# A change to a kernel

A Trainium2 kernel in Tile. Each change is traced through the code before it is run; then its result is given, and at the end why.

## The inputs

From the reference program:

~~~python
D_MODEL = 1024
BATCH = 1
SEQ = 256
DEPTH = 2
GRID_W = 64
CTX_LEN = 256
MIX_WIDTH = 2 * D_MODEL
SSD_WIDTH = D_MODEL
SSD_HEAD_DIM = 64
SSD_HEADS = SSD_WIDTH // SSD_HEAD_DIM
SSD_GROUPS = 2
SSD_HPG = SSD_HEADS // SSD_GROUPS
SSD_STATE = 128
SSD_CHUNK = 128
CONV_K = 3
CONV_CH = SSD_WIDTH + 2 * SSD_GROUPS * SSD_STATE
GLA_HEADS = 4
GLA_V_WIDTH = MIX_WIDTH - SSD_WIDTH
GLA_K_WIDTH = GLA_V_WIDTH // 2
GLA_DK = GLA_K_WIDTH // GLA_HEADS
GLA_DV = GLA_V_WIDTH // GLA_HEADS
GLA_GATE_RANK = 16
GLA_GATE_NORM = 16.0
GLA_CHUNK = 64
D_FF = 4 * D_MODEL
EPS = 1e-6
IN_COLS = (2 * SSD_WIDTH + 2 * SSD_GROUPS * SSD_STATE + 2 * SSD_HEADS
           + 2 * GLA_K_WIDTH + 2 * GLA_V_WIDTH + 2 * GLA_GATE_RANK)
kernel_name = 'hybrid_ssd_gla_prefix_dit_block'
_drawn_inputs = setup_inputs
def setup_inputs(seed: int = 0) -> dict:
    key = jax.random.key(seed)
    ks = jax.random.split(key, 24)
    D = D_MODEL
    f32 = jnp.float32
    def nrm(k, shape, scale):
        return jax.random.normal(k, shape, f32) * scale
    dt0 = jnp.exp(jax.random.uniform(ks[10], (DEPTH, 2, SSD_HEADS), f32)
                  * (math.log(0.1) - math.log(0.001)) + math.log(0.001))
    return {
        'x': nrm(ks[0], (BATCH, SEQ, D), 1.0),
        'c': nrm(ks[1], (BATCH, D), 1.0),
        'ctx': nrm(ks[2], (BATCH, CTX_LEN, D), 1.0),
        'c_ctx': nrm(ks[3], (D,), 1.0),
        'w_ada': nrm(ks[4], (DEPTH, D, 6 * D), 0.5 * D ** -0.5),
        'b_ada': nrm(ks[5], (DEPTH, 6 * D), 0.02),
        'norm1_g': 1.0 + nrm(ks[6], (DEPTH, D), 0.02),
        'w_in': nrm(ks[7], (DEPTH, D, IN_COLS), D ** -0.5),
        'conv_w': nrm(ks[8], (DEPTH, CONV_K, CONV_K, CONV_CH), 1.0 / CONV_K),
        'conv_b': nrm(ks[9], (DEPTH, CONV_CH), 0.02),
        'dt_bias': dt0 + jnp.log(-jnp.expm1(-dt0)),
        'a_log': jnp.log(jax.random.uniform(ks[11], (DEPTH, 2, SSD_HEADS), f32, minval=1.0, maxval=16.0)),
        'd_skip': 1.0 + nrm(ks[12], (DEPTH, 2, SSD_HEADS), 0.02),
        'ssd_norm_g': 1.0 + nrm(ks[13], (DEPTH, SSD_WIDTH), 0.02),
        'gla_w2': nrm(ks[14], (DEPTH, 2, GLA_GATE_RANK, GLA_K_WIDTH), GLA_GATE_RANK ** -0.5),
        'gla_b2': nrm(ks[15], (DEPTH, 2, GLA_K_WIDTH), 0.02),
        'gla_norm_g': 1.0 + nrm(ks[16], (DEPTH, GLA_DV), 0.02),
        'w_out': nrm(ks[17], (DEPTH, MIX_WIDTH, D), MIX_WIDTH ** -0.5),
        'norm2_g': 1.0 + nrm(ks[18], (DEPTH, D), 0.02),
        'w_ff1': nrm(ks[19], (DEPTH, D, D_FF), D ** -0.5),
        'w_ff2': nrm(ks[20], (DEPTH, D_FF, D), D_FF ** -0.5),
        'final_norm_g': 1.0 + nrm(ks[21], (D,), 0.02),
    }
def setup_inputs(seed=0):
    import zlib
    import numpy as np
    out = dict(_drawn_inputs(seed))
    spreads = {}
    factors = {'norm1_g': 4.978,
     'conv_b': 26.261,
     'd_skip': 200.0,
     'ssd_norm_g': 52.018,
     'gla_b2': 8.0,
     'gla_norm_g': 26.95,
     'norm2_g': 12.348,
     'final_norm_g': 20.732}
    for name, (base, spread) in spreads.items():
        noise = np.random.default_rng([zlib.crc32(name.encode()), seed]).standard_normal(out[name].shape)
        drawn = base * np.exp(spread * noise) if base else spread * noise
        out[name] = __import__('jax').numpy.asarray(drawn.astype(out[name].dtype))
    for name, factor in factors.items():
        out[name] = (out[name] * factor).astype(out[name].dtype)
    return out
~~~

## The kernel

This version passes the check below. Parts that the changes do not touch are left out, as marked.

~~~python
from contextlib import ExitStack, nullcontext
import concourse.bass as bass
import concourse.tile as tile
from concourse import mybir
from concourse.masks import make_identity
from concourse._compat import with_exitstack
F32 = mybir.dt.float32
BF16 = mybir.dt.bfloat16
F32R = mybir.dt.float32r
I32 = mybir.dt.int32
AF = mybir.ActivationFunctionType
ALU = mybir.AluOpType
PSUM = bass.MemoryType.PSUM
P = 128
D = 1024
KD = D // P
T = 512
EPS = 1e-6
C_Z, C_X, C_B, C_C, C_DT, C_Q, C_K, C_V, C_R, C_GA = (
    0, 1024, 2048, 2304, 2560, 2592, 3104, 3616, 4640, 5664)
CFG = {'acts': [[0, 0], [0, 0]],
 'ahead': [[700, 2500], [400, 400], [400, 400], [400, 300]],
 'aprio': 0,
 'bufs': [4, 24, 6, 5, 3, 4, 1, 2, 2, 3],
 'fi': [0, 1],
 'first': [['A', 'A'], ['fr', 'fr'], ['A', 'A'], ['A', 'A']],
 'gap': [[[[0, 'A'], [1, 'A'], [2, 'A']], [[3, 'A']], [[4, 'bc']]],
         [[[18, 'A'], [19, 'A']], [[16, 'bc']], []], [[[20, 'A'], [21, 'A']], [[22, 'A']], [[23, 'A']]]],
 'lp': 2,
 'lprio': [0, 0, 0, 0],
 'nprio': [2500, 0],
 'order': [['v0', 'x00', 'e020', 'e09', 'e111', 'e17', 'e010', 'x01', 'e15', 'C0', 'e012', 'e08', 'e015',
            'e113', 'e013', 'sm', 'B0', 'e114', 'e19', 'e110', 'e017', 'e021', 'e022', 'sf0', 'cb0', 'wa0',
            'e011', 'e16', 'sb0', 'e019', 'wb0', 'e016', 'k0', 'e112', 'q0', 'g0', 'z0', 'B1', 'e115', 'hz0',
            'D01', 'T01', 'e023', 'D00', 'C1', 'T00', 'U00', 'x10', 'x11', 'oz00', 'A00', 'O00', 'U01',
            'oz03', 'A01', 'O01', 'e018', 'oz01', 'sf1', 'q1', 'oz02', 'k1', 'cb1', 'wa1', 'g1', 'r0', 'e18',
            'sb1', 'hr0', 'v1', 'wb1', 'e014', 'z1', 'D11', 'T11', 'D10', 'or01', 'T10', 'U10', 'U11', 'or00',
            'A11', 'A10', 'O11', 'e117', 'O10', 'r1', 'hz1', 'or02', 'oz12', 'oz10', 'or03', 'hr1', 'oz11',
            'or11', 'or10', 'or12', 'oz13', 'or13'],
           ['v0', 'sm', 'C0', 'x00', 'x01', 'B0', 'sb0', 'q0', 'g0', 'sf0', 'cb0', 'x10', 'k0', 'wa0', 'D01',
            'wb0', 'D00', 'T01', 'T00', 'U00', 'z0', 'k1', 'A00', 'U01', 'hz0', 'O00', 'g1', 'A01', 'B1',
            'O01', 'x11', 'C1', 'r0', 'sf1', 'q1', 'D11', 'oz00', 'oz01', 'cb1', 'hr0', 'wa1', 'oz02', 'oz03',
            'wb1', 'v1', 'sb1', 'D10', 'T11', 'T10', 'U10', 'A10', 'U11', 'z1', 'A11', 'O11', 'O10', 'or01',
            'or02', 'r1', 'or00', 'hz1', 'oz10', 'hr1', 'oz11', 'or10', 'or11', 'or12', 'oz12', 'or03',
            'or13', 'oz13']],
 'tanh': [{'r0': 0, 'r1': 1, 'x0': 1, 'x1': 0, 'z0': 1, 'z1': 1},
          {'r0': 0, 'r1': 0, 'x0': 0, 'x1': 1, 'z0': 1, 'z1': 0}],
 'up': [{'A00': 100,
         'B0': 30,
         'D00': -30,
         'D01': -100,
         'D10': 100,
         'O00': 30,
         'O01': 1000,
         'O10': 30,
         'T00': 100,
         'T01': 1000,
         'T10': 100,
         'U00': -100,
         'U01': 300,
         'U10': -30,
         'cb1': -100,
         'e013': 300,
         'e017': 300,
         'e019': 30,
         'e021': 300,
         'e08': -300,
         'e111': 300,
         'e117': 100,
         'e15': 300,
         'e16': -30,
         'e18': 100,
         'e19': -300,
         'hr1': 30,
         'hz1': 1000,
         'or01': 30,
         'or02': 100,
         'or03': 30,
         'or10': 100,
         'or12': 300,
         'or13': -100,
         'oz01': 100,
         'q1': -300,
         'sb1': 300,
         'x00': 1000,
         'x11': 30},
        {'A01': -30,
         'A11': 30,
         'B1': 30,
         'D10': 30,
         'D11': -100,
         'O00': 100,
         'O10': 300,
         'T00': 30,
         'T10': -30,
         'U10': -30,
         'cb0': 30,
         'cb1': -30,
         'g0': -30,
         'hr0': 30,
         'hz0': -30,
         'or00': -30,
         'oz10': 30,
         'oz11': -30,
         'oz13': -30,
         'r1': -30,
         'sb0': -30,
         'sb1': -100,
         'sf1': -100,
         'v0': 100,
         'wa1': -100,
         'wb0': 300,
         'z0': -100}],
 'wf': [0, 30, 30, 30]}
@with_exitstack
def hybrid_kernel(ctx, tc, x, c, ctx_in, c_ctx, w_ada, b_ada, norm1_g, w_in, conv_w, conv_b,
                  dt_bias, a_log, d_skip, ssd_norm_g, gla_w2, gla_b2, gla_norm_g, w_out,
                  norm2_g, w_ff1, w_ff2, final_norm_g, out):
    nc = tc.nc
    V, S, G, PE = nc.vector, nc.scalar, nc.gpsimd, nc.tensor
    cp = ctx.enter_context(tc.tile_pool(name="cp", bufs=1))
    wp = ctx.enter_context(tc.tile_pool(name="wp", bufs=3))
    mp = ctx.enter_context(tc.tile_pool(name="mp", bufs=1))
    acc = ctx.enter_context(tc.tile_pool(name="acc", bufs=4, space=PSUM))
    spp = ctx.enter_context(tc.tile_pool(name="spp", bufs=3, space=PSUM))
    fpp = ctx.enter_context(tc.tile_pool(name="fpp", bufs=1, space=PSUM))
    dp = ctx.enter_context(tc.tile_pool(name="dp", bufs=2, space=bass.MemoryType.DRAM))
    cfg = CFG
    ahead = [(0, 0)]
    uid = [0]
    NA, NT, NB, NS, NC, NR, NE, NH, NF, NP_ = cfg["bufs"]
    def nm(s):
        uid[0] += 1
        return f"{s}{uid[0]}"
    def mt(n="t", dt=F32):
        return mp.tile([P, T], dt, tag="t", bufs=NT, name=nm(n))
    def bt_(n="b"):
        return mp.tile([P, T], F32, tag="bc", bufs=NB, name=nm(n))
    def sc(n="s"):
        return mp.tile([P, T], F32, tag="s", bufs=NS, name=nm(n))
    def big(shape, n="A", dt=F32):
        return mp.tile(shape, dt, tag="A", bufs=NA, name=nm(n))
    def spt():
        return spp.tile([P, 512], F32, tag="sp", name=nm("sp"))
    def act_(o, i, f, **kw):
        return S.activation(o, i, f, **kw)
    ident = cp.tile([P, P], F32, name="ident")
    make_identity(nc, ident)
    ones = cp.tile([P, 1], F32, name="ones")
    V.memset(ones, 1.0)
    mhalf = cp.tile([P, 4], F32, name="mhalf")
    V.memset(mhalf, -0.5)
    mle_i = cp.tile([P, P], I32, name="mle_i")
    mge_i = cp.tile([P, P], I32, name="mge_i")
    mle = cp.tile([P, P], F32, name="mle")
    mge = cp.tile([P, P], F32, name="mge")
    for t_, sgn in ((mle_i, 1), (mle, 1), (mge_i, -1), (mge, -1)):
        G.memset(t_, 1)
        G.affine_select(t_, t_, pattern=[[sgn, P]], compare_op=ALU.is_ge, fill=0.0, base=0,
                        channel_multiplier=-sgn)
    m128 = cp.tile([P, 513], BF16, name="m128")
    m64 = cp.tile([P, 513], BF16, name="m64")
# ... lines 163 to 165 left out
    hT = cp.tile([P, KD, T], F32, name="hT")
    mods = [cp.tile([P, 48, 2], F32, name=f"mod{l}") for l in range(2)]
    gc1 = [cp.tile([P, KD, 2], F32, name=f"gc1_{l}") for l in range(2)]
    gc2 = [cp.tile([P, KD, 2], F32, name=f"gc2_{l}") for l in range(2)]
    cs = cp.tile([P, KD, 32], F32, name="cs")
    dtb = [cp.tile([48, 1], F32, name=f"dtb{l}") for l in range(2)]
    acol = [cp.tile([48, 1], F32, name=f"acol{l}") for l in range(2)]
    dsk = [cp.tile([P, 16], F32, name=f"dsk{l}") for l in range(2)]
    pA = cp.tile([P, P], F32, name="pA")
    pB = [cp.tile([P, 108], F32, name=f"pB{l}") for l in range(2)]
    pD = cp.tile([P, 84], F32, name="pD")
    ld = nc.scalar.dma_start
    def cols(dst, rows, n):
        ps = spt()
        PE.transpose(ps[:, 0:n], rows[0:n], ident[0:n, 0:n])
        V.tensor_copy(dst, ps[:, 0:n])
    def load_cond():
        V.memset(cs, 0.0)
        act_(cs[:, 0, :], cs[:, 0, :], AF.Tanh)
        r = sc("rc")
        ld(r[0:8, 0:P], c.rearrange("a (f p) -> (a f) p", p=P))
# ... lines 187 to 194 left out
        act_(ct, cc, AF.Tanh, scale=0.5)
        V.scalar_tensor_tensor(ct, ct, 1.0, cc, op0=ALU.add, op1=ALU.mult)
        for i in range(2):
            V.tensor_scalar_mul(cs[:, :, i], ct[:, 8 * i:8 * i + 8], 0.5)
        cols(pA, ra[:, 0:P], P)
    def load_tokens():
        xr = []
        ss = cp.tile([P, 4], F32, tag="ss", name=nm("ss"), bufs=3)
        junk = hT[:, 6:8, :].rearrange("p f t -> p (f t)")
        for src in (ctx_in, x):
            xt = big([P, 2, D], "xr")
            for i in range(2):
                nc.sync.dma_start(xt[:, i, :], src[0, i * P:(i + 1) * P, :])
                act_(junk, xt[:, i, :], AF.Square, accum_out=ss[:, len(xr):len(xr) + 1])
                xr.append(xt[:, i, :])
        y = rsqrt(ss, 4, 1.0 / D)
        for f in range(KD):
            ps = spt()
            for i in range(4):
                PE.transpose(ps[:, i * P:(i + 1) * P], xr[i][:, f * P:(f + 1) * P], ident)
            if f % 2:
                V.tensor_copy(hT[:, f, :], ps)
# ... lines 217 to 219 left out
    def load_params():
        r2 = sc("r2")
        nc.sync.dma_start(r2[0:24, 0:P], conv_b.rearrange("l (f p) -> (l f) p", p=P))
        nc.sync.dma_start(r2[24:40, 0:P], ssd_norm_g.rearrange("l (f p) -> (l f) p", p=P))
        nc.sync.dma_start(r2[40:56, 0:P], gla_b2.rearrange("l d (f p) -> (l d f) p", p=P))
        nc.sync.dma_start(r2[56:64, 0:P], final_norm_g.rearrange("(f p) -> f p", p=P))
        nc.sync.dma_start(r2[64:68, 0:P], gla_norm_g.rearrange("l (f p) -> (l f) p", p=P))
        rB = sc("rB")
        for l in range(2):
            nc.sync.dma_start(rB[0:108, l * P:(l + 1) * P], conv_w[l].rearrange("a b (f p) -> (a b f) p", p=P))
        dr = sc("dr")[:, 0:64].rearrange("p (a b c) -> p a b c", a=2, b=2)
        nc.sync.dma_start(dr, d_skip.unsqueeze(0).to_broadcast([P, 2, 2, 16]))
        for l in range(2):
            V.tensor_tensor(dsk[l], dr[:, l, 0, :], dr[:, l, 1, :], op=ALU.add)
            V.memset(dtb[l], 0.0)
            V.memset(acol[l], -1e4)
            for d in range(2):
                nc.sync.dma_start(dtb[l][32 * d:32 * d + 16], dt_bias[l, d].unsqueeze(1))
                nc.sync.dma_start(acol[l][32 * d:32 * d + 16], a_log[l, d].unsqueeze(1))
        cols(pD[:, 16:84], r2[:, 0:P], 68)
        V.tensor_scalar_mul(pD[:, 16:40], pD[:, 16:40], 0.5)
# ... lines 241 to 244 left out
    def bada(l, f):
        return pA[:, l * 48 + f:l * 48 + f + 1]
    cb_col = lambda l, f: pD[:, 16 + l * 12 + f:17 + l * 12 + f]
    sn_col = lambda l, f: pD[:, 40 + l * 8 + f:41 + l * 8 + f]
# ... lines 249 to 252 left out
    cw_col = lambda l, ky, kx, f: pB[l][:, (ky * 3 + kx) * 12 + f:(ky * 3 + kx) * 12 + f + 1]
    last_ld = [None]
    def wraw(src, nk, ncol, tag="wraw"):
        raw = wp.tile([P, nk, ncol], F32, tag=tag, bufs=NR, name=nm("wr"))
        last_ld[0] = nc.sync.dma_start(raw, src.rearrange("(k p) c -> p k c", p=P))
        return raw
    def wsplit(raw, nk, ncol):
        hi = wp.tile([P, nk, ncol], F32R, tag="whi", bufs=NH, name=nm("wh"))
        lo = wp.tile([P, nk, ncol], F32R, tag="wlo", bufs=NH, name=nm("wl"))
        act_(hi, raw, AF.Copy)
        V.tensor_tensor(lo, raw, hi.bitcast(F32), op=ALU.subtract)
        return hi, lo
    def wblock(src, nk, ncol):
        with tc.high_priority(offset=ahead[0][0]):
            return wsplit(wraw(src, nk, ncol), nk, ncol)
    last_mm = [None]
    loaded = {}
    def mm3(ps, a, b, start, stop):
        PE.matmul(ps, lhsT=a[0], rhs=b[0], start=start, stop=False)
        PE.matmul(ps, lhsT=a[0], rhs=b[1], start=False, stop=False)
        last_mm[0] = PE.matmul(ps, lhsT=a[1], rhs=b[0], start=False, stop=stop)
    def ada_raws(l, b, tags):
        raws = []
        for half in range(2):
            src = w_ada[l, half * 512:(half + 1) * 512, b * 256:(b + 1) * 256]
            if tags[half] == "A":
                if half == 0:
                    rawA = big([P, KD, 256], "wr")
                    nc.sync.dma_start(rawA, w_ada[l, :, b * 256:(b + 1) * 256].rearrange("(k p) c -> p k c", p=P))
                raws += [rawA[:, half * 4 + j, :] for j in range(4)]
            elif tags[half] == "fr":
                if half == 0:
                    rawF = wp.tile([P, KD, 256], F32, tag="fr", bufs=NF, name=nm("wr"))
                    nc.sync.dma_start(rawF, w_ada[l, :, b * 256:(b + 1) * 256].rearrange("(k p) c -> p k c", p=P))
                raws += [rawF[:, half * 4 + j, :] for j in range(4)]
            elif tags[half] in ("t", "bc"):
                for q in range(2):
                    pool, nb = {"t": (mp, NT), "bc": (mp, NB)}[tags[half]]
                    raw = pool.tile([P, 2, 256], F32, tag=tags[half], bufs=nb, name=nm("wr"))
                    nc.sync.dma_start(raw, src[q * 256:(q + 1) * 256].rearrange("(k p) c -> p k c", p=P))
                    raws += [raw[:, 0, :], raw[:, 1, :]]
            else:
                raw = wraw(src, 4, 256, tags[half])
                raws += [raw[:, j, :] for j in range(4)]
        return raws
    def ada(l, b, boot=False, tags=("wraw", "wraw"), pre=None):
        ps = spt() if boot else fpp.tile([P, 512], F32, tag="fp", name=nm("fp"))
        if not boot:
            rawF = wp.tile([P, KD, 256], F32, tag="fr", bufs=NF, name=nm("wr"))
            nc.sync.dma_start(rawF, w_ada[l, :, b * 256:(b + 1) * 256].rearrange("(k p) c -> p k c", p=P))
        if not boot:
            raws = [rawF[:, j, :] for j in range(KD)]
        elif pre is not None:
            raws = pre
        else:
            raws = ada_raws(l, b, tags)
        for half in range(2):
            for j in range(4):
                with ExitStack() as one_go:
                    if not boot and (half or j):
                        one_go.enter_context(tc.issue_after(last_mm[0].ins))
                        one_go.enter_context(tc.high_priority(offset=6000))
                    last_mm[0] = PE.matmul(ps[32 * j:32 * j + 32, 0:256], lhsT=cs[:, half * 4 + j, :], rhs=raws[half * 4 + j],
                                           start=half == 0, stop=half == 1, tile_position=(0, 32 * j))
        if tags[1] != "fr":
            part = raws[4]
        else:
            part = sc("part")[:, 0:256] if boot else cp.tile([P, 256], F32, tag="part", name=nm("part"))
        act_(part, ps[:, 0:256], AF.Copy)
        def second():
            p2 = (spt() if boot else ps)[:, 256:512]
            for i in range(2):
                last_mm[0] = PE.transpose(p2[:, i * P:(i + 1) * P], part[:, i * P:(i + 1) * P], ident)
            m = mods[l][:, b * 2:b * 2 + 2, :]
            V.reduce_sum(m, p2.rearrange("p (a g c) -> p a c g", g=4, c=32)[:, :, 0:2, :],
                         axis=mybir.AxisListType.X)
            V.tensor_tensor(m, m, pA[:, l * 48 + b * 2:l * 48 + b * 2 + 2].unsqueeze(2).to_broadcast([P, 2, 2]),
                            op=ALU.add)
        return second
    def ada_late(l, b):
        with tc.high_priority(offset=cfg["aprio"]):
            ada(l, b, tags=("fr", "fr"))()
    def gains(l, which, f0, f1):
        gc = (gc1, gc2)[which][l]
        s0 = 8 + 24 * which
        g0 = 96 + 16 * which + 8 * l
        V.scalar_tensor_tensor(gc[:, f0:f1], mods[l][:, s0 + f0:s0 + f1, :], 1.0,
                               pA[:, g0 + f0:g0 + f1].unsqueeze(2).to_broadcast([P, f1 - f0, 2]),
                               op0=ALU.add, op1=ALU.mult)
        return gc
    def rsqrt(src, n, mean, eps=EPS):
        v = cp.tile([P, n], F32, tag=f"rsv{n}", name=nm("rsv"), bufs=3)
        y = cp.tile([P, n], F32, tag=f"rsy{n}", name=nm("rsy"), bufs=3)
        V.tensor_scalar(v, src, mean, eps, op0=ALU.mult, op1=ALU.add)
        G.tensor_tensor(y, v, mhalf[:, 0:n], op=ALU.pow)
        return y
    def rms_stats(t0):
        n = (T - t0) // P
        ss = spt()
        s_ = sc("sq")
        for f in range(KD):
            sq = sc("sq") if f else s_
            act_(sq[:, t0:T], hT[:, f, t0:T], AF.Square)
            if f:
                V.tensor_tensor(s_[:, t0:T], s_[:, t0:T], sq[:, t0:T], op=ALU.add)
        for i in range(n):
            last_mm[0] = PE.matmul(ss[:, i:i + 1], lhsT=s_[:, t0 + i * P:t0 + (i + 1) * P], rhs=ones,
                                   start=True, stop=True)
        return rsqrt(ss[:, 0:n], n, 1.0 / D)
    def segs(t0):
        return [(0, 256, 1), (256, 512, 0)] if t0 == 0 else [(256, 512, 0)]
    def norm_bc(y, t0):
        bc = spt()
        for i in range((T - t0) // P):
            last_mm[0] = PE.matmul(bc[:, t0 + i * P:t0 + (i + 1) * P], lhsT=y[:, i:i + 1].to_broadcast([P, P]),
                                   rhs=ident, start=True, stop=True)
        return bc
    def norm_tiles(l, which, t0, bc, f0, f1):
        gc = gains(l, which, f0, f1)
        u = []
        for f in range(f0, f1):
# ... lines 374 to 376 left out
            for a, b, v in segs(t0):
                m = mods[l][:, 24 * which + f, v:v + 1]
                V.scalar_tensor_tensor(t_[:, a:b], hT[:, f, a:b], gc[:, f, v:v + 1], bc[:, a:b],
                                       op0=ALU.mult, op1=ALU.mult)
                act_(uh[:, a:b], t_[:, a:b], AF.Identity, bias=m)
                V.scalar_tensor_tensor(ul[:, a:b], t_[:, a:b], m, uh[:, a:b].bitcast(F32),
                                       op0=ALU.add, op1=ALU.subtract)
            u.append((uh, ul))
        return u
    def norm_u(l, which, t0, gap):
        rest = []
        def fillers(g):
            for b, tag in g:
                with tc.issue_after(last_mm[0].ins):
                    rest.append(ada(1, b, True, (tag, tag)))
        fillers(gap[0])
        with tc.issue_after(last_mm[0].ins), tc.high_priority(offset=cfg["nprio"][0]):
            y = rms_stats(t0)
        fillers(gap[1])
        with tc.issue_after(last_mm[0].ins), tc.high_priority(offset=cfg["nprio"][0]):
            bc = norm_bc(y, t0)
        fillers(gap[2])
        with tc.high_priority(offset=cfg["nprio"][1]):
            u = norm_tiles(l, which, t0, bc, 0, 4) + norm_tiles(l, which, t0, bc, 4, 8)
        for second in rest:
            second()
        return u
    def usl(u, k, a, b):
        return (u[k][0][:, a:b], u[k][1][:, a:b])
    def wsl(w, k, a, b):
        return (w[0][:, k, a:b], w[1][:, k, a:b])
    def proj_fm(w, u, c0, n, t0, evac, nk=KD, ub=0):
        ncol = 256 if n % 256 == 0 else 128
        bk = 1024 // ncol
        for b in range(n // ncol):
            cc = c0 + b * ncol
            ws = [wblock(w[i * bk * P:(i + 1) * bk * P, cc:cc + ncol], bk, ncol) for i in range(nk // bk)]
            nf = ncol // P
            pss = [acc.tile([P, T], F32, tag="acc", name=nm("acc")) for _ in range(nf)]
            for k0 in range(0, nk, bk):
                for f in range(nf):
                    for k in range(k0, min(nk, k0 + bk)):
                        mm3(pss[f][:, t0:T], wsl(ws[k // bk], k % bk, f * P, (f + 1) * P),
                            usl(u, k, t0 - ub, T - ub), k == 0, k == nk - 1)
            with tc.high_priority(offset=ahead[0][1]):
                for f in range(nf):
                    evac(b * nf + f, pss[f])
    def proj_fk(w, u, c0, t0, evac):
        pss = [acc.tile([P, T], F32, tag="acc", name=nm("acc")) for _ in range(4)]
        for b in range(4):
            wb = wblock(w[b * 2 * P:(b + 1) * 2 * P, c0:c0 + 512], 2, 512)
            for kk in range(2):
                k = b * 2 + kk
                for f in range(4):
                    mm3(pss[f][:, t0:T], wsl(wb, kk, f * P, (f + 1) * P), usl(u, k, t0, T), k == 0, k == KD - 1)
        for f in range(4):
            with tc.high_priority(offset=ahead[0][1]):
                evac(f, pss[f])
    def proj_tm(w, u, c0, t0, evac, pre=None):
        tl = list(range(t0 // P, 4))
        pss = {i: acc.tile([P, T], F32, tag="acc", name=nm("acc")) for i in tl}
        for b in range(4):
            with tc.high_priority(offset=cfg["wf"][b]) if pre is not None else nullcontext():
                if pre is not None and b == 0:
                    wb = wsplit(loaded["w"], 2, 512)
                else:
                    wb = wblock(w[b * 2 * P:(b + 1) * 2 * P, c0:c0 + 512], 2, 512)
            for i in tl:
                with tc.issue_after(last_mm[0].ins) if pre is not None else nullcontext():
                    for kk in range(2):
                        k = b * 2 + kk
# ... lines 448 to 453 left out
    def small(l, u):
        wv = w_in[l].rearrange("(k p) c -> p k c", p=P)
        ps = acc.tile([P, T], F32, tag="acc", name=nm("acc"))
        for b in range(2):
            raw = wp.tile([P, 4, P], F32, tag="wraw", bufs=NR, name=nm("wr"))
# ... lines 459 to 469 left out
        for d in range(2):
# ... lines 471 to 474 left out
            w = mp.tile([P, 512], F32R, tag=f"w2{d}", name=nm("w2"), bufs=1)
# ... lines 476 to 478 left out
        ga = mp.tile([P, T], F32R, tag="ga", name=nm("ga"), bufs=1)
# ... lines 480 to 494 left out
        V.scalar_tensor_tensor(t1, t1, 0.0, t2, op0=ALU.max, op1=ALU.add)
# ... lines 496 to 500 left out
        sums = dp.tile([2, 16, T], F32, tag="sums", name=nm("sums"))
# ... lines 502 to 511 left out
        for s_ in (sA, sB):
# ... lines 513 to 515 left out
            tm = mp.tile([P, 4, 64], F32, tag=f"tm{len(tms)}", name=nm("tm"), bufs=1)
# ... lines 517 to 519 left out
        naf = mp.tile([P, 4, 16], F32, tag="naf", name=nm("naf"), bufs=1)
        V.tensor_scalar_mul(naf, tms[0][:, :, 0:16], -1.0)
        decs = []
        for d in range(2):
# ... lines 524 to 528 left out
            dec = mp.tile([P, 4, 16], F32, tag=f"dec{d}", name=nm("dec"), bufs=1)
            V.tensor_copy(dec, pd[:, 0:64].rearrange("p (i r) -> p i r", r=16))
            decs.append(dec)
        return dict(ga=ga, w2=w2, sums=sums, tm1=tms[0], naf=naf, tm2=tms[1], dec=decs)
    def silu_half(dst, a, tanh, tmp=None):
        if not tanh:
            act_(dst, a, AF.Silu, scale=2.0)
            return
        t_ = dst if tmp is None else tmp
        act_(t_, a, AF.Tanh)
        V.scalar_tensor_tensor(dst, t_, 1.0, a, op0=ALU.add, op1=ALU.mult)
    def conv(l, f, ps, t0, dst, th):
        a = mp.tile([P, T], F32, tag="cv", bufs=NC, name=nm("cv"))
# ... lines 542 to 559 left out
        if dst is None:
            dst = a
            if th:
                tmp = mp.tile([P, T], F32, tag="cv", bufs=NC, name=nm("cv"))[:, t0:T]
        silu_half(dst[:, t0:T], a[:, t0:T], th, tmp)
        return dst
    def bcast(ap, n):
        return ap.unsqueeze(2).to_broadcast([ap.shape[0], ap.shape[1], n])
    def to_tok(src, dst):
        ps = spt()
        for i in range(4):
            PE.transpose(ps[:, i * P:(i + 1) * P], src[:, i * P:(i + 1) * P], ident)
        act_(dst, ps.rearrange("p (i c) -> p i c", c=P), AF.Copy)
    def to_heads(slabs, tl, gcol):
        t0 = tl[0] * P
        ps = spt()
        for i in tl:
            PE.transpose(ps[:, i * P:(i + 1) * P], slabs(i), ident)
        hh = mt("hh", F32R)
        hl = mt("hl", F32R)
        act_(hh[:, t0:T], ps[:, t0:T], AF.Copy, scale=gcol)
        V.scalar_tensor_tensor(hl[:, t0:T], ps[:, t0:T], gcol, hh[:, t0:T].bitcast(F32),
                               op0=ALU.mult, op1=ALU.subtract)
        return hh, hl
    def ssd_x(l, g, u, r, b):
        th = cfg["tanh"][l][f"x{g}"]
        if b == 0:
            r["x"] = big([P, 4, 512], "xt")
        def evX(f, ps):
            sx = conv(l, g * 4 + f, ps, 0, None, th)
            to_tok(sx, r["x"][:, :, f * P:(f + 1) * P])
        proj_fm(w_in[l], u, C_X + g * 512 + b * 256, 256, 0, lambda f, ps: evX(2 * b + f, ps))
    def ssd_b(l, g, u, r):
        th = cfg["tanh"][l][f"x{g}"]
        r["B"] = bt_("BT")
        r["Bt"] = bt_("Bt").rearrange("p (i c) -> p i c", c=P)
        def evB(f, ps):
            conv(l, 8 + g, ps, 0, r["B"], th)
            to_tok(r["B"], r["Bt"])
        proj_fm(w_in[l], u, C_B + g * P, P, 0, evB)
    def ssd_c(l, g, u, r, t0):
        th = cfg["tanh"][l][f"x{g}"]
        r["C"] = bt_("CT")
        proj_fm(w_in[l], u, C_C + g * P, P, t0, lambda f, ps: conv(l, 10 + g, ps, t0, r["C"], th))
    def ssd_state(l, g, r, sm, t0, d):
        tl = list(range(t0 // P, 4))
        CT, Bt, xt = r["C"], r["Bt"], r["x"]
# ... lines 607 to 614 left out
        def h3(t_):
            return t_.rearrange("p (h q) -> p h q", q=64)
        order = ((0, 1, 2, 3), (1, 0, 3, 2))[d]
# ... lines 618 to 640 left out
    def ssd_cb(g, r, t0):
        tl = list(range(t0 // P, 4))
        n = len(tl)
        BT, CT = r["B"], r["C"]
        def v3(t_):
            return t_[:, t0:T].rearrange("p (i t) -> p i t", t=P)
# ... lines 647 to 653 left out
    def ssd_heads(g, r, sm, t0, hps):
# ... lines 655 to 657 left out
        tm1, sums, naf = sm["tm1"], sm["sums"], sm["naf"]
        def v3(t_):
            return t_[:, t0:T].rearrange("p (i t) -> p i t", t=P)
        for hp in hps:
            py = spt()
            for hh in range(2):
# ... lines 664 to 666 left out
                for d in range(2):
                    pa = mp.tile([P, T], F32, tag="pr", bufs=NP_, name=nm("pr"))
# ... lines 669 to 691 left out
    def ssd_z(l, g, r, u, t0):
# ... lines 693 to 695 left out
        ss = cp.tile([P, 4], F32, tag="ss", name=nm("ss"), bufs=3)
        th = cfg["tanh"][l][f"z{g}"]
        def ev(i, ps):
            z = sc("z")
            if th:
                act_(z, ps, AF.Tanh, scale=0.5)
                V.scalar_tensor_tensor(z, z, 1.0, ps, op0=ALU.add, op1=ALU.mult)
                V.scalar_tensor_tensor(y[:, i], y[:, i], 0.5, z, op0=ALU.mult, op1=ALU.mult)
            else:
                act_(z, ps, AF.Silu)
                V.tensor_tensor(y[:, i], y[:, i], z, op=ALU.mult)
            act_(z, y[:, i], AF.Square, accum_out=ss[:, i:i + 1])
# ... lines 708 to 714 left out
    def ssd_hd(l, g, r, t0):
        y = r["y"]
        return [to_heads(lambda i: y[:, i, f * P:(f + 1) * P], list(range(t0 // P, 4)), sn_col(l, g * 4 + f))
                for f in range(4)]
    def gla_gates(l, p, sm):
        g = []
        for hh in range(2):
            for d in range(2):
                h = 2 * p + hh
                qk = mp.tile([P, 2, 4, 3, 64], F32, tag="Q", bufs=4, name=nm("qk"))
# ... lines 725 to 743 left out
    def gla_k(l, p, u, r, t0, key):
        r[key] = []
        def ev(f, ps):
            t_ = bt_(key)
            act_(t_[:, t0:T], ps[:, t0:T], AF.Copy)
            r[key].append(t_)
        proj_fm(w_in[l], u, (C_K if key == "k" else C_Q) + p * 256, 256, t0, ev)
    def gla_v(l, p, u, r, pre=None):
        vt = r["v"] = big([P, 4, 512], "vt")
        proj_tm(w_in[l], u, C_V + p * 512, 0, lambda i, ps: act_(vt[:, i, :], ps, AF.Copy), pre)
    def gla_scan(l, p, r, t0):
# ... lines 755 to 760 left out
        def v4(t_):
            return t_.rearrange("p (i s t) -> p i s t", s=2, t=64)
        def decays(hh):
            for d in range(2):
                q, k = r["q"][hh], r["k"][hh]
                qk, ep, c_ = r["g"][2 * hh + d]
                em = mp.tile([P, T], F32, tag="em", name=nm("em"), bufs=NE)
                dd = mp.tile([P, 4, 2], F32, tag="dd", name=nm("dd"), bufs=6)
# ... lines 769 to 784 left out
        def keys(hh):
            for d in range(2):
                ko = 64 if d == 0 else 0
                pk = spt()
                km[hh, d] = (r["q"], r["k"])[d][hh]
                for i in orders[d][:3]:
                    PE.transpose(pk[:, i * P:(i + 1) * P], kl[hh, d][:, i, ko:ko + P], ident)
                for a, b in ((0, 384),) if d == 0 else ((0, 256), (384, 512)):
                    act_(km[hh, d][:, a:b], pk[:, a:b], AF.Copy)
        def states(hh):
# ... lines 795 to 797 left out
            def home(d, i):
                if (d, i) in ((1, 2), (1, 3)):
                    return xs[hh][:, (i - 2) * 256:(i - 1) * 256]
                return r["o"][:, hh, i]
            for idx in range(3):
                ps = spt()
                for d in range(2):
# ... lines 805 to 813 left out
                    else:
# ... lines 815 to 817 left out
                        else:
                            V.tensor_scalar(ns, ns, d2, None, op0=ALU.mult)
                    St[hh, d, nx] = ns
        def att(hh):
            at = []
            for d in range(2):
                pa = spt()
                for i in tl:
                    for s in range(2):
                        PE.matmul(pa[64 * s:64 * s + 64, i * P:(i + 1) * P],
                                  lhsT=kl[hh, d][:, i, 128 * s:128 * s + 64],
                                  rhs=ql[hh, d][:, i, 64 * s:64 * s + P], start=True, stop=True,
                                  tile_position=(0, 64 * s))
                a_ = km[hh, d]
                G.memset(a_[:, t0:T], 0.0)
                V.copy_predicated(a_[:, t0:T].rearrange("p (i t) -> p i t", t=P),
                                  (mle_i, mge_i)[d].unsqueeze(1).to_broadcast([P, n, P]),
                                  pa[:, t0:T].rearrange("p (i t) -> p i t", t=P))
                at.append(a_)
            V.tensor_tensor(at[0][:, t0:T], at[0][:, t0:T], at[1][:, t0:T], op=ALU.add)
        def outs(hh):
            o = r["o"]
            if "rs" not in r:
                r["rs"] = cp.tile([P, 2, 4], F32, tag="grs", name=nm("grs"), bufs=2)
            rs = r["rs"]
            ss = cp.tile([P, 4], F32, tag="ss", name=nm("ss"), bufs=3)
            for i in tl:
                if i % 2 == 0:
                    po = spt()
                p_ = po[:, (i % 2) * 256:(i % 2) * 256 + 256]
                ops = [(km[hh, 0][:, i * P:(i + 1) * P], vsl(hh, i))]
                for d in range(2):
                    if (hh, d, i) in St:
                        ops.append((ql[hh, d][:, i, 64 * d:64 * d + P], St[hh, d, i]))
                for j, (a, b) in enumerate(ops):
                    PE.matmul(p_, lhsT=a, rhs=b, start=j == 0, stop=j == len(ops) - 1)
                act_(o[:, hh, i], p_, AF.Copy)
                act_(km[hh, 1][:, 0:256], o[:, hh, i], AF.Square, accum_out=ss[:, i:i + 1])
            v = cp.tile([P, 4], F32, tag="rsv4", name=nm("rsv"), bufs=3)
            V.tensor_scalar(v[:, i0:4], ss[:, i0:4], 1.0 / 256, EPS, op0=ALU.mult, op1=ALU.add)
            G.tensor_tensor(rs[:, hh, i0:4], v[:, i0:4], mhalf[:, i0:4], op=ALU.pow)
            if cfg["tanh"][l][f"r{p}"]:
                V.tensor_scalar_mul(rs[:, hh, i0:4], rs[:, hh, i0:4], 0.5)
        r["fn"] = dict(D=decays, T=keys, U=states, A=att, O=outs)
    def gla_r(l, p, r, u, t0):
        o = r["o"]
        th = cfg["tanh"][l][f"r{p}"]
        def ev(i, ps):
            z = sc("z")
            if th:
                act_(z, ps, AF.Tanh, scale=0.5)
                V.scalar_tensor_tensor(z, z, 1.0, ps, op0=ALU.add, op1=ALU.mult)
            else:
                act_(z, ps, AF.Silu)
            for h in range(2):
                V.scalar_tensor_tensor(o[:, h, i], o[:, h, i], r["rs"][:, h, i:i + 1], z[:, h * 256:h * 256 + 256],
                                       op0=ALU.mult, op1=ALU.mult)
        proj_tm(w_in[l], u, C_R + p * 512, t0, ev)
    def gla_hd(l, p, r, t0):
        o = r["o"]
        return [to_heads(lambda i: o[:, f // 2, i, f % 2 * P:(f % 2 + 1) * P], list(range(t0 // P, 4)),
                         gn_col(l, f % 2)) for f in range(4)]
    def add_res(l, which, t0):
        def ev(f, ps):
            for a, b, v in segs(t0):
                V.scalar_tensor_tensor(hT[:, f, a:b], ps[:, a:b], mods[l][:, 16 + 24 * which + f, v:v + 1],
                                       hT[:, f, a:b], op0=ALU.mult, op1=ALU.add)
        return ev
    def out_part(l, row0, hd, t0, b):
        ev = add_res(l, 0, t0)
        proj_fm(w_out[l, row0:row0 + 512], hd, b * 256, 256, t0, lambda f, ps: ev(2 * b + f, ps), nk=4)
    def mixer(l, u, t0, pre):
        S = [{}, {}]
        Gr = [{}, {}]
        H = {}
        env = {}
        def first():
            gla_v(l, 0, u, Gr[0], pre)
            ahead[0] = cfg["ahead"][l]
        def gates(p):
            Gr[p]["g"] = gla_gates(l, p, env["sm"])
            gla_scan(l, p, Gr[p], t0)
        U = {"v0": first, "sm": lambda: env.__setitem__("sm", small(l, u))}
        for g in range(2):
            U.update({
# ... lines 903 to 905 left out
                f"C{g}": lambda g=g: ssd_c(l, g, u, S[g], t0),
                f"sf{g}": lambda g=g: ssd_state(l, g, S[g], env["sm"], t0, 0),
                f"sb{g}": lambda g=g: ssd_state(l, g, S[g], env["sm"], t0, 1),
                f"cb{g}": lambda g=g: ssd_cb(g, S[g], t0),
                f"wa{g}": lambda g=g: ssd_heads(g, S[g], env["sm"], t0, (0, 1)),
                f"wb{g}": lambda g=g: ssd_heads(g, S[g], env["sm"], t0, (2, 3)),
                f"z{g}": lambda g=g: ssd_z(l, g, S[g], u, t0),
                f"hz{g}": lambda g=g: H.__setitem__(g, ssd_hd(l, g, S[g], t0)),
                f"g{g}": lambda g=g: gates(g),
                f"k{g}": lambda g=g: gla_k(l, g, u, Gr[g], 0, "k"),
                f"q{g}": lambda g=g: gla_k(l, g, u, Gr[g], t0, "q"),
                f"r{g}": lambda g=g: gla_r(l, g, Gr[g], u, t0),
                f"hr{g}": lambda g=g: H.__setitem__(2 + g, gla_hd(l, g, Gr[g], t0)),
            })
            for c_ in "DTUAO":
                for hh in range(2):
                    U[f"{c_}{g}{hh}"] = lambda g=g, c_=c_, hh=hh: Gr[g]["fn"][c_](hh)
            for b in range(4):
                U[f"oz{g}{b}"] = lambda g=g, b=b: out_part(l, 512 * g, H[g], t0, b)
                U[f"or{g}{b}"] = lambda g=g, b=b: out_part(l, 1024 + 512 * g, H[2 + g], t0, b)
        U["v1"] = lambda: gla_v(l, 1, u, Gr[1])
        if l == 0:
            for la in range(2):
                for b in range(8 - 8 * la, 24):
                    if la and any(b == q[0] for g_ in cfg["gap"] for p_ in g_ for q in p_):
                        continue
                    U[f"e{la}{b}"] = lambda la=la, b=b: ada_late(la, b)
        order = cfg["order"][l]
        assert sorted(order) == sorted(U), set(order) ^ set(U)
        for n_ in order:
            if n_ in cfg["up"][l]:
                with tc.high_priority(offset=cfg["up"][l][n_]):
                    U[n_]()
            else:
                U[n_]()
    def ff(l, u, t0):
        n = T - t0
        nf = 2048 // n
        prev = None
        def second(part, hid):
            proj_fm(w_ff2[l, part * nf * P:(part + 1) * nf * P], hid, 0, D, t0, add_res(l, 1, t0), nk=nf, ub=t0)
        for part in range(32 // nf):
            hh = big([P, nf, n], "hh", F32R)
            hl = big([P, nf, n], "hl", F32R)
            def ev(f, ps):
                t_ = sc("ft")
                act_(t_[:, t0:T], ps[:, t0:T], AF.Relu)
                act_(hh[:, f], t_[:, t0:T], AF.Square)
                V.tensor_tensor(t_[:, t0:T], t_[:, t0:T], t_[:, t0:T], op=ALU.mult)
                V.tensor_tensor(hl[:, f], t_[:, t0:T], hh[:, f].bitcast(F32), op=ALU.subtract)
            if part == 0:
                proj_fk(w_ff1[l], u, 0, t0, ev)
                if nf > 4:
                    proj_fm(w_ff1[l], u, 512, nf * P - 512, t0, lambda f, ps: ev(4 + f, ps))
            else:
                proj_fm(w_ff1[l], u, part * nf * P, nf * P, t0, ev)
            if prev is not None:
                second(*prev)
            prev = (part, [(hh[:, f], hl[:, f]) for f in range(nf)])
        second(*prev)
    u0 = []
    sec = {}
    def first_load(b):
        for f in (b, b + 4):
            loaded[f] = ada_raws(0, f, cfg["first"][b])
            if f == 0:
                loaded["w"] = wraw(w_in[0][0:2 * P, C_V:C_V + 512], 2, 512)
    def first_ada(b):
        for f in (b, b + 4):
            with tc.issue_after(last_mm[0].ins):
                sec[f] = ada(0, f, True, pre=loaded[f])
    def first_tiles(b):
        for f in (b, b + 4):
            with tc.issue_after(last_mm[0].ins):
                sec.pop(f)()
        u0.extend(norm_tiles(0, 0, 0, bc0, 2 * b, 2 * b + 2))
    def first_u(b, i):
        if b < 3 and i == 0:
            with tc.high_priority(offset=cfg["lprio"][b + 1]):
                first_load(b + 1)
        if b < 3 and i == cfg["fi"][0]:
            first_ada(b + 1)
        if b < 3 and i == cfg["fi"][1]:
            with tc.high_priority(offset=cfg["nprio"][0]):
                first_tiles(b + 1)
        if (b, i) == (cfg["lp"], 3):
            with tc.issue_after(last_ld[0].ins):
                load_params()
    load_cond()
# ... lines 995 to 997 left out
    first_ada(0)
    with tc.high_priority(offset=cfg["nprio"][0]):
        first_tiles(0)
    for l in range(2):
        t0 = 0 if l == 0 else 256
        u = norm_u(l, 0, 0, cfg["gap"][1]) if l else u0
        mixer(l, u, t0, None if l else first_u)
        ahead[0] = cfg["ahead"][2 + l]
        u = norm_u(l, 1, t0, cfg["gap"][2 * l])
        ff(l, u, t0)
    if True:
        pts = []
        for i in range(2):
            for b in range(2):
                pts.append((i, b, acc.tile([P, T], F32, tag="acc", name=nm("acc"))))
        for f in range(KD):
            V.tensor_scalar(hT[:, f, 0:256], hT[:, f, 256:T], fin_col(f), None, op0=ALU.mult)
            for i, b, ps in pts:
                if f // 4 == b:
                    PE.transpose(ps[:, f % 4 * P:f % 4 * P + P], hT[:, f, i * P:(i + 1) * P], ident)
        y = rms_stats(256)
        for i, b, ps in pts:
            ot = sc("ot")
            if b == 0:
                V.tensor_scalar(ot, ps, y[:, i:i + 1], None, op0=ALU.mult)
            else:
                act_(ot, ps, AF.Copy, scale=y[:, i:i + 1])
            nc.sync.dma_start(out[0, i * P:(i + 1) * P, b * 512:(b + 1) * 512], ot)
_INS = ['x', 'c', 'ctx', 'c_ctx', 'w_ada', 'b_ada', 'norm1_g', 'w_in', 'conv_w', 'conv_b', 'dt_bias', 'a_log',
        'd_skip', 'ssd_norm_g', 'gla_w2', 'gla_b2', 'gla_norm_g', 'w_out', 'norm2_g', 'w_ff1', 'w_ff2',
        'final_norm_g']
_OUTS = [((1, 256, 1024), 'float32')]
def kernel(**inputs):
    import numpy as _np
    import concourse.bacc as _bacc
    import concourse.tile as _tile
    from concourse import mybir as _mybir
    from concourse.bass_utils import run_bass_kernel_spmd as _run
    nc = _bacc.Bacc("TRN2", target_bir_lowering=False, num_devices=1,
                    dynamic_dma_scratch_size=512)
    arrays, args = {}, []
    for name in _INS:
        a = _np.ascontiguousarray(inputs[name])
        arrays[f"in_{name}_dram"] = a
        args.append(nc.dram_tensor(f"in_{name}_dram", a.shape, _mybir.dt.from_np(a.dtype), kind="ExternalInput").ap())
    for i, (shape, dtype) in enumerate(_OUTS):
        dt = _mybir.dt.from_np(_np.dtype(dtype))
        args.append(nc.dram_tensor(f"out_{i}_dram", shape, dt, kind="ExternalOutput").ap())
    with _tile.TileContext(nc) as tc:
        hybrid_kernel(tc, *args)
    r = _run(nc, [arrays], core_ids=[0])
# ... lines 1049 to 1051 left out
~~~

## The check

Each version is built for the chip and then run in the instruction-level simulator with its race detector on. The run must end, and the outputs must be finite and agree with the reference within bounds. A version can fail by a data race, a semaphore race, a deadlock, NaN or inf, wrong values, a read of memory that it has not written, or a refusal by the build. The simulator fills memory that was never written with NaN and refuses most reads of bytes that still belong to an earlier tile. Tile gives a tile its slot at its first write; tiles of one tag take their slots in the order in which the code first writes them, while other ready work may be reordered; a deadlock over slots is found when the kernel is built.

## Change 1, to the kernel above

~~~diff
--- before.py
+++ after.py
@@ -29,14 +29,13 @@
  'lp': 2,
  'lprio': [0, 0, 0, 0],
  'nprio': [2500, 0],
- 'order': [['v0', 'x00', 'e020', 'e09', 'e111', 'e17', 'e010', 'x01', 'e15', 'C0', 'e012', 'e08', 'e015',
-            'e113', 'e013', 'sm', 'B0', 'e114', 'e19', 'e110', 'e017', 'e021', 'e022', 'sf0', 'cb0', 'wa0',
-            'e011', 'e16', 'sb0', 'e019', 'wb0', 'e016', 'k0', 'e112', 'q0', 'g0', 'z0', 'B1', 'e115', 'hz0',
-            'D01', 'T01', 'e023', 'D00', 'C1', 'T00', 'U00', 'x10', 'x11', 'oz00', 'A00', 'O00', 'U01',
-            'oz03', 'A01', 'O01', 'e018', 'oz01', 'sf1', 'q1', 'oz02', 'k1', 'cb1', 'wa1', 'g1', 'r0', 'e18',
-            'sb1', 'hr0', 'v1', 'wb1', 'e014', 'z1', 'D11', 'T11', 'D10', 'or01', 'T10', 'U10', 'U11', 'or00',
-            'A11', 'A10', 'O11', 'e117', 'O10', 'r1', 'hz1', 'or02', 'oz12', 'oz10', 'or03', 'hr1', 'oz11',
-            'or11', 'or10', 'or12', 'oz13', 'or13'],
+ 'order': [['v0', 'x00', 'e020', 'e09', 'e010', 'x01', 'C0', 'e012', 'e08', 'e015', 'e013', 'sm', 'B0',
+            'e017', 'e021', 'e022', 'sf0', 'cb0', 'wa0', 'e011', 'sb0', 'e019', 'wb0', 'e016', 'k0', 'q0',
+            'g0', 'z0', 'B1', 'hz0', 'D01', 'T01', 'e023', 'D00', 'C1', 'T00', 'U00', 'x10', 'x11', 'oz00',
+            'A00', 'O00', 'U01', 'oz03', 'A01', 'O01', 'e018', 'oz01', 'sf1', 'q1', 'oz02', 'k1', 'cb1',
+            'wa1', 'g1', 'r0', 'sb1', 'hr0', 'v1', 'wb1', 'e014', 'z1', 'D11', 'T11', 'D10', 'or01', 'T10',
+            'U10', 'U11', 'or00', 'A11', 'A10', 'O11', 'O10', 'r1', 'hz1', 'or02', 'oz12', 'oz10', 'or03',
+            'hr1', 'oz11', 'or11', 'or10', 'or12', 'oz13', 'or13'],
            ['v0', 'sm', 'C0', 'x00', 'x01', 'B0', 'sb0', 'q0', 'g0', 'sf0', 'cb0', 'x10', 'k0', 'wa0', 'D01',
             'wb0', 'D00', 'T01', 'T00', 'U00', 'z0', 'k1', 'A00', 'U01', 'hz0', 'O00', 'g1', 'A01', 'B1',
             'O01', 'x11', 'C1', 'r0', 'sf1', 'q1', 'D11', 'oz00', 'oz01', 'cb1', 'hr0', 'wa1', 'oz02', 'oz03',
@@ -65,12 +64,6 @@
          'e019': 30,
          'e021': 300,
          'e08': -300,
-         'e111': 300,
-         'e117': 100,
-         'e15': 300,
-         'e16': -30,
-         'e18': 100,
-         'e19': -300,
          'hr1': 30,
          'hz1': 1000,
          'or01': 30,
@@ -112,6 +105,8 @@
          'wb0': 300,
          'z0': -100}],
  'wf': [0, 30, 30, 30]}
+SUM_GROUPS = [(5, 3, 2, 2), (17, 1, 2, 4), (8, 4, 1, 2), (12, 4, 1, 2)]
+LATE_SUMS = {b + i for b, n, _, _ in SUM_GROUPS for i in range(n)}
 @with_exitstack
 def hybrid_kernel(ctx, tc, x, c, ctx_in, c_ctx, w_ada, b_ada, norm1_g, w_in, conv_w, conv_b,
                   dt_bias, a_log, d_skip, ssd_norm_g, gla_w2, gla_b2, gla_norm_g, w_out,
@@ -332,6 +327,39 @@
     def ada_late(l, b):
         with tc.high_priority(offset=cfg["aprio"]):
             ada(l, b, tags=("fr", "fr"))()
+    pooled = []
+    def ada_chunks(l):
+        for b, nb, nv, nk in SUM_GROUPS:
+            n = nb * 256
+            sums = mp.tile([P, nv, n], F32, tag="Q", bufs=4, name=nm("as"))
+            pooled.append((b, nb, nv, sums))
+            for k0 in range(0, KD, nk):
+                raw = wp.tile([P, nk, n], F32, tag="fr", bufs=NF, name=nm("wr"))
+                with tc.issue_after(last_ld[0].ins):
+                    nc.sync.dma_start(raw, w_ada[l, k0 * P:(k0 + nk) * P, b * 256:b * 256 + n]
+                                      .rearrange("(k p) c -> p k c", p=P))
+                yield
+                for k in range(k0, k0 + nk):
+                    for v in range(nv):
+                        if k == 0:
+                            V.tensor_scalar(sums[:, v], raw[:, 0], cs[:, 0, v:v + 1], None, op0=ALU.mult)
+                        else:
+                            V.scalar_tensor_tensor(sums[:, v], raw[:, k - k0], cs[:, k, v:v + 1], sums[:, v],
+                                                   op0=ALU.mult, op1=ALU.add)
+    def ada_sums(l):
+        ps = spt()
+        c = 0
+        for b, nb, nv, sums in pooled:
+            nf = nb * 2
+            for v in range(nv):
+                for j in range(nf):
+                    with tc.issue_after(last_mm[0].ins):
+                        last_mm[0] = PE.matmul(ps[:, c + v * nf + j:c + v * nf + j + 1], lhsT=sums[:, v, j * P:(j + 1) * P],
+                                               rhs=ones, start=True, stop=True)
+            for v in range(nv):
+                V.tensor_tensor(mods[l][:, b * 2:b * 2 + nf, v], ps[:, c + v * nf:c + v * nf + nf],
+                                pA[:, l * 48 + b * 2:l * 48 + b * 2 + nf], op=ALU.add)
+            c += nv * nf
     def gains(l, which, f0, f1):
         gc = (gc1, gc2)[which][l]
         s0 = 8 + 24 * which
@@ -927,7 +955,7 @@
         if l == 0:
             for la in range(2):
                 for b in range(8 - 8 * la, 24):
-                    if la and any(b == q[0] for g_ in cfg["gap"] for p_ in g_ for q in p_):
+                    if la and (b in LATE_SUMS or any(b == q[0] for g_ in cfg["gap"] for p_ in g_ for q in p_)):
                         continue
                     U[f"e{la}{b}"] = lambda la=la, b=b: ada_late(la, b)
         order = cfg["order"][l]
@@ -942,6 +970,7 @@
         n = T - t0
         nf = 2048 // n
         prev = None
+        chunks = ada_chunks(1)
         def second(part, hid):
             proj_fm(w_ff2[l, part * nf * P:(part + 1) * nf * P], hid, 0, D, t0, add_res(l, 1, t0), nk=nf, ub=t0)
         for part in range(32 // nf):
@@ -959,9 +988,15 @@
                     proj_fm(w_ff1[l], u, 512, nf * P - 512, t0, lambda f, ps: ev(4 + f, ps))
             else:
                 proj_fm(w_ff1[l], u, part * nf * P, nf * P, t0, ev)
+            if l == 0:
+                next(chunks, None)
             if prev is not None:
                 second(*prev)
+                if l == 0:
+                    next(chunks, None)
             prev = (part, [(hh[:, f], hl[:, f]) for f in range(nf)])
+        if l == 0:
+            ada_sums(1)
         second(*prev)
     u0 = []
     sec = {}
~~~

### Trace

**Step 1. The diff, hunk by hunk.**
- `order[0]`: twelve `e1…` units are taken out.
- `up[0]`: the six priority entries of those units are taken out.
- New `SUM_GROUPS` and `LATE_SUMS` as (first block, blocks, vectors, k per chunk).
- `ada_chunks(l)`: a generator; tiles in tags `"Q"` (mp, 4) and `"fr"` (wp, NF), DMAs on the sync queue, VectorE sums.
- `ada_sums(l)`: one PSUM tile of tag `sp`, matmuls against `ones`, adds into `mods[l]`.
- `mixer`: the skip condition for `U` is widened.
- `ff`: the generator is created; `next` is called in two places; `ada_sums(1)` comes before the last `second`.

**Step 2. Does the assert on the order still hold?**
`assert sorted(order) == sorted(U)`. For `la=1`, b runs 0 to 23. The gap lists hold 0,1,2,3,4, 18,19,16, 20,21,22,23. `LATE_SUMS` is 5,6,7, 17, 8..11, 12..15. Together these are all 24, so no `e1` name enters `U`. The removed names are e111, e17, e15, e113, e114, e19, e110, e112, e115, e16, e18, e117: exactly the twelve late blocks. The e0 names left are 20,9,10,12,8,15,13,17,21,22,11,19,16,23,18,14, which is 8..23. The remaining names keep their sequence. `order[1]` is untouched and has no e names, and `U` gets them only at `l == 0`. The assert holds.

**Step 3. Does the generator run to its end?**
Chunks: group 5 has 8/2 = 4, group 17 has 8/4 = 2, group 8 has 4, group 12 has 4, so 14 yields. The sums of chunk 14 run only on a fifteenth `next`. In `ff` for l=0, t0=0: n=512, nf=4, `range(8)`. The first `next` runs 8 times, and the one under `prev is not None` runs 7 times: 15. The fifteenth resumes after yield 14, does k=6,7 of block 12, and ends with the default None. `pooled` then holds four complete entries. The count is exact, with nothing to spare.
For l=1 the generator is made but never started, so it emits nothing.

**Step 4. Loop trips of the sums.**
First trip: b=5, n=768, raw `[P,2,768]`, source rows 0:256, columns 1280:2048. k=0: `tensor_scalar(sums[:, v], raw[:, 0], cs[:, 0, v:v+1])` for v=0,1 writes every column of both planes. k=1: `raw[:, 1]` with `cs[:, 1, v:v+1]`, accumulated in place. Middle: b=17, k0=4, raw `[P,4,256]`, `raw[:, k-4]`, k=4..7. Last: b=12, k0=6, columns 3072:4096, `raw[:, 0]` and `raw[:, 1]` for k=6,7. Each `sums` plane is started once at k=0, so no unwritten byte is read. All operands are fp32 SBUF tiles at partition 0, with the scalar a `[P,1]` operand. The two SBUF inputs share a quadrant, so the hang condition the Trainium skill gives for VectorE is not met.

**Step 5. Same mathematics as the matmul form?**
Old: lhsT `cs[:, k, :]` and rhs raw block k, summed over k and partition, and `reduce_sum` over four groups g. New: per-partition products summed over k, then `lhsT=sums[:, v, j*P:(j+1)*P]`, `rhs=ones` sums over the partition. The output row is column j*128+m of the group, which is feature `b*2+j`, partition m. The old write goes to `b*2:b*2+2` with bias `pA[:, l*48 + b*2…]`, and the new uses the same base with nf columns. Index v is the cs column in both. The values are equal up to fp32 rounding.

**Step 6. Is the single-vector case safe?**
Blocks 8..15 write only v=0 of features 16..31. Who reads v=1 there for l=1? `gains` reads both v, at 8..15 (blocks 4..7) and 32..39 (blocks 16..19). Of these the sums supply 5,6,7 and 17, all with nv=2. `norm_tiles` at which=0 reads 0..7, from gap blocks. At which=1 it reads 24..31 with `segs(256)`, v=0 only. `add_res` at l=1 has t0=256, v=0 only. No printed line reads the unwritten column.

**Step 7. Are mods[1] values written before they are read?**
The first readers of features 10..15 are the `gains` calls of `norm_u(1, 0, 0, …)`, traced after `ff(0)`, which contains `ada_sums(1)`. Feature 34,35 and 16..31 are read later. Tile tracks these accesses, so the dependency is recorded.

**Step 8. Sizes of the borrowed tags.**
`"Q"`: qk is 2·4·3·64 = 1536 fp32. Sums are 2·768 = 1536, 512, 1024, 1024, so there is no growth. `"fr"`: the old tile is 2048 fp32; the new raws are 1536, 1024, 2048. No growth either.

**Step 9. Could the slots lock?**
`"Q"` has four slots and four sums tiles all live until `ada_sums`. Earlier owners, the layer 0 qk tiles, have all printed users inside mixer 0, traced earlier. The next owners are layer 1's qk, first written after the sums. Could a sum wait on a later tile? The last sum needs only its raw and `cs`. `ada_sums` precedes every layer 1 qk in code, and its matmuls need nothing from layer 1. No cycle.
`"fr"` has NF=2. Each `next` finishes the former raw's sums before creating the next raw, so at most the outstanding one plus one being freed are used. Layer 0's `ada_late` tiles are older. `gap` blocks use `A` and `bc`. No cycle.

**Step 10. The ordering edges.**
`issue_after(last_ld[0].ins)` ties a chunk DMA to the latest `wraw` DMA, both sync-queue and already traced. That load needs whi/wlo and acc progress of earlier code, never the chunk. The `with` closes before `yield`, so no context leaks into `ff`. In `ada_sums` each matmul follows `last_mm[0]`, the last `mm3` of `second` for part 6. That does not depend on the sums. The edges are only forward. Data arrival is not left to issue order: VectorE reads of raw and its slot reuse are tracked by Tile.

**Step 11. PSUM in ada_sums.**
Columns: 12 + 4 + 8 + 8 = 32 of 512, in one bank. Offsets c are 0, 12, 16, 24. Each matmul is its own group with `start=True, stop=True`. By the Trainium skill's PSUM page, the first-matmul flag clears bits over the bank and not data, so earlier finished columns keep values. VectorE reads group one while TensorE might write group two in the same bank, which would be a collision if unordered, but Tile serialises two engines on one bank within a tensor. Each `tensor_tensor` reads one PSUM input and only written columns, of matching `[P, nf]` shape. The `sp` tile is first written after layer 0's and before `rms_stats` of layer 1, with its release by the last add.

**Step 12. Left-out lines.**
Parts of `load_cond`, `norm_tiles`, `gla_gates`, `mixer` and `proj_tm` are not printed. `cs` columns 0 and 1 and all 96 used `pA` bias columns are written in `load_cond` by printed calls. Nothing new rests on the rest.

**Step 13. Weighing.**
No fault was found. The riskiest new access is the read of the last group's `sums` in `ada_sums`, which would be incomplete with one `next` fewer. The pair of `next(chunks, None)` calls, 8 + 7 = 15 against 14 yields, closes it. Second is the `nv=1` choice, closed by `segs(256)` using v=0 only. The forecast is that the version passes.

Verdict before the run: it passes the check (chance of passing: 91 in 100).

### Result

The version passed the check.

## Why change 1 passed

A near version was refused by the build:

~~~text
ValueError: I-4753: Engine Pool is invalid for TensorScalarPtr instruction. Must be DVE. A scalar_tensor_tensor runs only on the Vector engine (DVE), and the compiler refuses the program. Use nc.vector.scalar_tensor_tensor
  line 1081, in kernel: hybrid_kernel(tc, *args)
  line 1041, in hybrid_kernel: ff(l, u, t0)
  line 993, in ff: next(chunks, None)
  line 346, in ada_chunks: G.scalar_tensor_tensor(sums[:, v], raw[:, k - k0], cs[:, k, v:v + 1], sums[:, v],
~~~

From that version to this one (the hunks that bear on the fault; 3 others are left out):

~~~diff
--- before.py
+++ after.py
@@ -339,12 +339,12 @@
                     nc.sync.dma_start(raw, w_ada[l, k0 * P:(k0 + nk) * P, b * 256:b * 256 + n]
                                       .rearrange("(k p) c -> p k c", p=P))
+                yield
                 for k in range(k0, k0 + nk):
                     for v in range(nv):
                         if k == 0:
-                            G.tensor_scalar(sums[:, v], raw[:, 0], cs[:, 0, v:v + 1], None, op0=ALU.mult)
+                            V.tensor_scalar(sums[:, v], raw[:, 0], cs[:, 0, v:v + 1], None, op0=ALU.mult)
                         else:
-                            G.scalar_tensor_tensor(sums[:, v], raw[:, k - k0], cs[:, k, v:v + 1], sums[:, v],
+                            V.scalar_tensor_tensor(sums[:, v], raw[:, k - k0], cs[:, k, v:v + 1], sums[:, v],
                                                    op0=ALU.mult, op1=ALU.add)
-                yield
     def ada_sums(l):
         ps = spt()
@@ -990,8 +990,9 @@
                 proj_fm(w_ff1[l], u, part * nf * P, nf * P, t0, ev)
             if l == 0:
-                for _ in range(2):
-                    next(chunks, None)
+                next(chunks, None)
             if prev is not None:
                 second(*prev)
+                if l == 0:
+                    next(chunks, None)
             prev = (part, [(hh[:, f], hl[:, f]) for f in range(nf)])
         if l == 0:
~~~

The easiest place to break is the unfinished accumulation. In `ada_chunks` the `yield` stands between a chunk's DMA and its sums, so the last chunk is summed only by one more `next` than there are chunks. The four groups give 4 + 2 + 4 + 4 = 14 yields. In `ff` at layer 0, the `next` after the up-projection runs 8 times and the one after `second(*prev)` runs 7 times. That makes 15, and the fifteenth finishes block group 12 before `ada_sums(1)`. A missing sum would have left `mods[1]` wrong (not run).

The engine is the second place. The near version issued the same accumulation as `G.scalar_tensor_tensor`, and the message refuses it: "Engine Pool is invalid for TensorScalarPtr instruction. Must be DVE". The message traceback ends on that call, reached at k = 1, after the k = 0 `G.tensor_scalar` had been issued without complaint in that traceback. Here the line reads `V.scalar_tensor_tensor(sums[:, v], raw[:, k - k0], cs[:, k, v:v + 1], sums[:, v],`, which is DVE. The deciding rule comes from the message. The other differences, the `yield` moved ahead of the sums and the spread `next` calls, are not what the message blames.

On a chip. No chip run of this version is shown, and a pass in the simulator leaves that open.

The trace in hindsight. Steps 3 and 4 decided it: 15 calls against 14 yields, and every plane started at k = 0. Step 4 checked dtype, memory and quadrant but did not say that the engine must be DVE, the point on which the near version failed.

Step 10 is false where it says "each matmul follows `last_mm[0]`, the last `mm3` of `second` for part 6". Only the first of the 32 does; the other 31 follow the preceding sum matmul, since `last_mm[0]` is reassigned. The edges remain forward.

Step 12 leans on left-out lines, as the loads that fill `ra` and `cc` are not printed. The pass settles the slot doubt of step 9 for the build, and the values of steps 5 to 7 in the simulator.

To carry over. When work moves to a generator that yields between load and use, count the `next` calls against yields plus one. When elementwise sums with a per-partition scalar are placed on an engine, check that the engine accepts that instruction: the build takes `scalar_tensor_tensor` on DVE only.
